# First output projection: input loads split, reordered and moved onto the sync queue (attention output, residual, norm gain and bias)

A Trainium2 kernel in Tile, reviewed for correctness before it was run.

## The reference

~~~python
import math
import jax, jax.numpy as jnp
from jax import lax
import numpy as np
D_MODEL = 1024
BATCH = 1
SEQ = 1024
DEPTH = 2
CHUNK = 64
Q_BLOCK = 128
N_MIXERS = 2
N_A = (DEPTH + 1) // 2
N_B = DEPTH // 2
MLA_HEADS = 8
MLA_NOPE = 128
MLA_ROPE = 64
MLA_V = 128
MLA_Q_RANK = 384
MLA_KV_RANK = 256
MLA_IN = MLA_Q_RANK + MLA_KV_RANK + MLA_ROPE
ROPE_THETA = 10000.0
DIFF_HEADS = 8
DIFF_HEAD_DIM = 64
DIFF_V = 2 * DIFF_HEAD_DIM
DIFF_IN = 3 * DIFF_HEADS * 2 * DIFF_HEAD_DIM
D_FF = -(-8 * D_MODEL // (3 * 256)) * 256
ALPHA = (2 * DEPTH) ** 0.25
BETA = (8 * DEPTH) ** -0.25
LN_EPS = 1e-5
RMS_EPS = 1e-6
NEG_BIG = -1e30
kernel_name = "hybrid_mla_diffattn_deepnorm_encoder"
def _layernorm(x, g, b):
    x32 = x.astype(jnp.float32)
    mu = jnp.mean(x32, axis=-1, keepdims=True)
    var = jnp.mean(jnp.square(x32 - mu), axis=-1, keepdims=True)
    y = (x32 - mu) * lax.rsqrt(var + LN_EPS) * g.astype(jnp.float32) + b.astype(jnp.float32)
    return y.astype(x.dtype)
def _rmsnorm(x, g):
    x32 = x.astype(jnp.float32)
    y = x32 * lax.rsqrt(jnp.mean(jnp.square(x32), axis=-1, keepdims=True) + RMS_EPS)
    return (y * g.astype(jnp.float32)).astype(x.dtype)
def _chunk_mask(q_start, seq):
    q_idx = q_start + jnp.arange(Q_BLOCK)
    k_idx = jnp.arange(seq)
    return (k_idx[None, :] // CHUNK) <= (q_idx[:, None] // CHUNK)
def _rope_tables(seq, dtype):
    inv_freq = ROPE_THETA ** (-jnp.arange(0, MLA_ROPE, 2, dtype=jnp.float32) / MLA_ROPE)
    ang = jnp.arange(seq, dtype=jnp.float32)[:, None] * inv_freq[None, :]
    return jnp.cos(ang).astype(dtype), jnp.sin(ang).astype(dtype)
def _apply_rope(x, cos, sin):
    x1, x2 = jnp.split(x, 2, axis=-1)
    return jnp.concatenate([x1 * cos - x2 * sin, x1 * sin + x2 * cos], axis=-1)
def _to_blocks(t, n_blocks):
    b = t.shape[0]
    t = t.reshape((b, n_blocks, Q_BLOCK) + t.shape[2:])
    return jnp.moveaxis(t, 1, 0)
def _from_blocks(t):
    t = jnp.moveaxis(t, 0, 1)
    return t.reshape((t.shape[0], t.shape[1] * t.shape[2]) + t.shape[3:])
def _mla_mixer(x, w_in, g_q, g_kv, w_uq, w_ukv, w_o):
    b, s, _ = x.shape
    h = x @ w_in
    c_q, c_kv, k_rope = jnp.split(h, [MLA_Q_RANK, MLA_Q_RANK + MLA_KV_RANK], axis=-1)
    c_q = _rmsnorm(c_q, g_q)
    c_kv = _rmsnorm(c_kv, g_kv)
    q = (c_q @ w_uq).reshape(b, s, MLA_HEADS, MLA_NOPE + MLA_ROPE)
    q_nope, q_rope = q[..., :MLA_NOPE], q[..., MLA_NOPE:]
    kv = (c_kv @ w_ukv).reshape(b, s, MLA_HEADS, MLA_NOPE + MLA_V)
    k_nope, v = kv[..., :MLA_NOPE], kv[..., MLA_NOPE:]
    cos, sin = _rope_tables(s, x.dtype)
    q_rope = _apply_rope(q_rope, cos[:, None, :], sin[:, None, :])
    k_rope = _apply_rope(k_rope, cos, sin)
    scale = (MLA_NOPE + MLA_ROPE) ** -0.5
    n_blocks = s // Q_BLOCK
    def block(args):
        i, qn_b, qr_b = args
        logits = (jnp.einsum('bqhd,bkhd->bhqk', qn_b, k_nope, preferred_element_type=jnp.float32)
                  + jnp.einsum('bqhd,bkd->bhqk', qr_b, k_rope, preferred_element_type=jnp.float32))
        logits = jnp.where(_chunk_mask(i * Q_BLOCK, s), logits * scale, NEG_BIG)
        p = jax.nn.softmax(logits, axis=-1)
        o = jnp.einsum('bhqk,bkhd->bqhd', p.astype(v.dtype), v, preferred_element_type=jnp.float32)
        return o.astype(x.dtype)
    o = lax.map(block, (jnp.arange(n_blocks), _to_blocks(q_nope, n_blocks), _to_blocks(q_rope, n_blocks)))
    o = _from_blocks(o).reshape(b, s, MLA_HEADS * MLA_V)
    return o @ w_o
def _diff_mixer(x, w_in, lam_q1, lam_k1, lam_q2, lam_k2, g_sub, w_o, lambda_init):
    b, s, _ = x.shape
    qk_w = DIFF_HEADS * 2 * DIFF_HEAD_DIM
    h = x @ w_in
    q, k, v = jnp.split(h, [qk_w, 2 * qk_w], axis=-1)
    q = q.reshape(b, s, DIFF_HEADS, 2, DIFF_HEAD_DIM)
    k = k.reshape(b, s, DIFF_HEADS, 2, DIFF_HEAD_DIM)
    v = v.reshape(b, s, DIFF_HEADS, DIFF_V)
    f32 = jnp.float32
    lam = (jnp.exp(jnp.sum(lam_q1.astype(f32) * lam_k1.astype(f32)))
           - jnp.exp(jnp.sum(lam_q2.astype(f32) * lam_k2.astype(f32))) + lambda_init)
    slopes = jnp.exp2(-8.0 * jnp.arange(1, DIFF_HEADS + 1, dtype=f32) / DIFF_HEADS)
    scale = DIFF_HEAD_DIM ** -0.5
    n_blocks = s // Q_BLOCK
    k_pos = jnp.arange(s)
    def block(args):
        i, q_b = args
        q_pos = i * Q_BLOCK + jnp.arange(Q_BLOCK)
        dist = jnp.abs(q_pos[:, None] - k_pos[None, :]).astype(f32)
        logits = jnp.einsum('bqhmd,bkhmd->bmhqk', q_b, k, preferred_element_type=f32) * scale
        logits = logits - slopes[:, None, None] * dist
        logits = jnp.where(_chunk_mask(i * Q_BLOCK, s), logits, NEG_BIG)
        p = jax.nn.softmax(logits, axis=-1)
        a = p[:, 0] - lam * p[:, 1]
        o = jnp.einsum('bhqk,bkhe->bqhe', a.astype(v.dtype), v, preferred_element_type=f32)
        return o.astype(x.dtype)
    o = lax.map(block, (jnp.arange(n_blocks), _to_blocks(q, n_blocks)))
    o = _from_blocks(o)
    o = _rmsnorm(o, g_sub) * (1.0 - lambda_init)
    return o.reshape(b, s, DIFF_HEADS * DIFF_V) @ w_o
def _swiglu(x, w_gu, w_down):
    gate, up = jnp.split(x @ w_gu, 2, axis=-1)
    return (jax.nn.silu(gate) * up) @ w_down
def setup_inputs(seed: int = 0) -> dict:
    key = jax.random.key(seed)
    ks = jax.random.split(key, 24)
    n = jax.random.normal
    f = jnp.float32
    d = D_MODEL
    return {
        "x": n(ks[0], (BATCH, SEQ, d), f),
        "mla_w_in": n(ks[1], (N_A, d, MLA_IN), f) * d ** -0.5,
        "mla_g_q": 1.0 + 0.02 * n(ks[2], (N_A, MLA_Q_RANK), f),
        "mla_g_kv": 1.0 + 0.02 * n(ks[3], (N_A, MLA_KV_RANK), f),
        "mla_w_uq": n(ks[4], (N_A, MLA_Q_RANK, MLA_HEADS * (MLA_NOPE + MLA_ROPE)), f) * MLA_Q_RANK ** -0.5,
        "mla_w_ukv": n(ks[5], (N_A, MLA_KV_RANK, MLA_HEADS * (MLA_NOPE + MLA_V)), f) * MLA_KV_RANK ** -0.5,
        "mla_w_o": n(ks[6], (N_A, MLA_HEADS * MLA_V, d), f) * (MLA_HEADS * MLA_V) ** -0.5 * BETA,
        "diff_w_in": n(ks[7], (N_B, d, DIFF_IN), f) * d ** -0.5,
        "diff_lam_q1": 0.1 * n(ks[8], (N_B, DIFF_HEAD_DIM), f),
        "diff_lam_k1": 0.1 * n(ks[9], (N_B, DIFF_HEAD_DIM), f),
        "diff_lam_q2": 0.1 * n(ks[10], (N_B, DIFF_HEAD_DIM), f),
        "diff_lam_k2": 0.1 * n(ks[11], (N_B, DIFF_HEAD_DIM), f),
        "diff_g_sub": 1.0 + 0.02 * n(ks[12], (N_B, DIFF_V), f),
        "diff_w_o": n(ks[13], (N_B, DIFF_HEADS * DIFF_V, d), f) * (DIFF_HEADS * DIFF_V) ** -0.5 * BETA,
        "ln_mix_g": 1.0 + 0.02 * n(ks[14], (DEPTH, d), f),
        "ln_mix_b": 0.02 * n(ks[15], (DEPTH, d), f),
        "ffn_w_gu": n(ks[16], (DEPTH, d, 2 * D_FF), f) * d ** -0.5,
        "ffn_w_down": n(ks[17], (DEPTH, D_FF, d), f) * D_FF ** -0.5 * BETA,
        "ln_ffn_g": 1.0 + 0.02 * n(ks[18], (DEPTH, d), f),
        "ln_ffn_b": 0.02 * n(ks[19], (DEPTH, d), f),
    }
def reference(x, mla_w_in, mla_g_q, mla_g_kv, mla_w_uq, mla_w_ukv, mla_w_o,
              diff_w_in, diff_lam_q1, diff_lam_k1, diff_lam_q2, diff_lam_k2, diff_g_sub, diff_w_o,
              ln_mix_g, ln_mix_b, ffn_w_gu, ffn_w_down, ln_ffn_g, ln_ffn_b):
    h = x
    for i in range(DEPTH):
        j = i // N_MIXERS
        if i % N_MIXERS == 0:
            mix = _mla_mixer(h, mla_w_in[j], mla_g_q[j], mla_g_kv[j], mla_w_uq[j], mla_w_ukv[j], mla_w_o[j])
        else:
            lambda_init = 0.8 - 0.6 * math.exp(-0.3 * i)
            mix = _diff_mixer(h, diff_w_in[j], diff_lam_q1[j], diff_lam_k1[j], diff_lam_q2[j], diff_lam_k2[j],
                              diff_g_sub[j], diff_w_o[j], lambda_init)
        h = _layernorm(ALPHA * h + mix, ln_mix_g[i], ln_mix_b[i])
        h = _layernorm(ALPHA * h + _swiglu(h, ffn_w_gu[i], ffn_w_down[i]), ln_ffn_g[i], ln_ffn_b[i])
    return h
_drawn_inputs = setup_inputs
def setup_inputs(seed=0):
    import zlib
    import numpy as np
    out = dict(_drawn_inputs(seed))
    spreads = {}
    factors = {'mla_g_q': 8.0, 'mla_g_kv': 8.0, 'diff_lam_k1': 8.0, 'diff_lam_q2': 8.0, 'diff_g_sub': 8.0}
    for name, (base, spread) in spreads.items():
        noise = np.random.default_rng([zlib.crc32(name.encode()), seed]).standard_normal(out[name].shape)
        drawn = base * np.exp(spread * noise) if base else spread * noise
        out[name] = __import__('jax').numpy.asarray(drawn.astype(out[name].dtype))
    for name, factor in factors.items():
        out[name] = (out[name] * factor).astype(out[name].dtype)
    return out
~~~

## The kernel before

This version passed the check below.

Parts that the change does not touch are left out, as marked.

~~~python
import itertools
import math
from contextlib import ExitStack
import concourse.bass as bass
import concourse.tile as tile
from concourse import mybir
from concourse._compat import with_exitstack
F32 = mybir.dt.float32
F32R = mybir.dt.float32r
AF = mybir.ActivationFunctionType
ALU = mybir.AluOpType
PSUM = bass.MemoryType.PSUM
DRAM = bass.MemoryType.DRAM
P = 128
S = 1024
D = 1024
NTB = S // P
KD = D // P
H = 8
RQ = 384
RKV = 256
NQ = RQ // P
NKV = RKV // P
ROPE = 64
DFF = 2816
NFF = DFF // P
ALPHA = 4.0 ** 0.25
LN_EPS = 1e-5
RMS_EPS = 1e-6
MLA_SCALE = float(192.0 ** -0.5)
LAMBDA_INIT = 0.8 - 0.6 * math.exp(-0.3)
BIGF = 3.0e38
PS_BUFS = (4, 2, 2)
PS_BUFS_A = (2, 3, 3)
PS_BUFS_B = (3, 2, 2, 1)
LAST_ORDER = (6, 7, 4, 5, 2, 3, 0, 1)
# ... lines 37 to 69 left out
):
    nc = tc.nc
    V, A, G, T = nc.vector, nc.scalar, nc.gpsimd, nc.tensor
    cp = ctx.enter_context(tc.tile_pool(name="cp", bufs=1))
    sp = ctx.enter_context(tc.tile_pool(name="sp", bufs=8))
    ident = cp.tile([P, P], F32, tag="ident", name="ident")
    ones = cp.tile([P, P], F32, tag="ones", name="ones")
    cst = cp.tile([P, 48], F32, tag="cst", name="cst")
    edge = ctx.enter_context(tc.tile_pool(name="edge", bufs=1, side="right"))
    late = edge.tile([P, 504], F32, tag="edge", name="edge")
    wp = ctx.enter_context(tc.tile_pool(name="wp", bufs=3))
    big = ctx.enter_context(tc.tile_pool(name="big", bufs=5))
    ps, ps_bufs, ps_stack = None, None, None
    def banks(name, bufs):
        nonlocal ps, ps_bufs, ps_stack
        if ps_stack is not None:
            ps_stack.close()
        ps_stack, ps_bufs = ExitStack(), bufs
        ps = ps_stack.enter_context(tc.tile_pool(name=name, bufs=1, space=PSUM, reuse_waits="tile"))
    banks("ps0", PS_BUFS_A)
    dr = ctx.enter_context(tc.tile_pool(name="dr", bufs=1, space=DRAM))
# ... lines 91 to 97 left out
    def big_tile(name, dt=F32R):
        return big.tile([P, 2, 1024], dt, tag="big", name=name)
    def ps_s(name):
        return ps.tile([P, 512], F32, tag="s", bufs=ps_bufs[0], name=name)
    def ps_m(name):
        return ps.tile([P, 512], F32, tag="m", bufs=ps_bufs[1], name=name)
    def ps_t(name):
        return ps.tile([P, 512], F32, tag="t", bufs=ps_bufs[2], name=name)
    def ps_o(name):
        return ps.tile([P, 512], F32, tag="o", bufs=ps_bufs[3], name=name) if len(ps_bufs) > 3 else ps_m(name)
# ... lines 108 to 111 left out
    def small(name, n=1):
        return sp.tile([P, 2], F32, tag="small", name=name, bufs=22)[:, :n]
    newest = {}
    def load_w(src, cols, name, hi=None, lo=None, eng=None, raw=None, after=()):
        if raw is None:
            raw = wp.tile([P, 1024], F32, tag="wr", bufs=2, name=f"r_{name}")
        nc.sync.dma_start(raw[:, :cols], src)
        if hi is None:
            hi = wp.tile([P, 1024], F32R, tag="wh", name=f"h_{name}")
            lo = wp.tile([P, 1024], F32R, tag="wl", name=f"l_{name}")
        i = A.copy(hi[:, :cols], raw[:, :cols])
        j = (eng or G).tensor_tensor(lo[:, :cols], raw[:, :cols], f32(hi[:, :cols]), ALU.subtract)
        for k, key in zip((i, j), after):
            behind(k.ins, newest[key])
        return hi, lo
    def load_pairs(src, name):
        raw = wp.tile([P, 1024], F32, tag="wr", bufs=2, name=f"r_{name}")
        nc.sync.dma_start(raw, src)
        rows = []
        for i, tag in enumerate(("wh", "wl")):
            t = wp.tile([P, 2, 2, 256], F32R, tag=tag, name=f"{tag[1]}_{name}")
# ... lines 133 to 145 left out
    def bcast_row(pool, src, n, name, tag, eng=None):
        t = pool.tile([P, n], F32, tag=tag, name=name, bufs=1)
        (eng or nc.gpsimd).dma_start(t, src.partition_broadcast(P))
        return t
    def behind(i, j):
        tc.add_manual_dep(
# ... lines 152 to 155 left out
    def layer_norm(z, sums, junk, y, g, b, name, dst):
# ... lines 157 to 173 left out
        nc.sync.dma_start(dst, y)
        return squares[0].ins, centred.ins
    def to_xT(y, xT, tb, name, where):
        hf, c = tb // 4, (tb % 4) * P
# ... lines 178 to 186 left out
    def new_xT(pool, name):
        t = {
            (p, hf): pool.tile([P, KD, 512], F32R, tag=f"xT{p}{hf}", name=f"xT{p}{hf}_{name}")
# ... lines 190 to 192 left out
    def softmax_block(lp, q_pass, s_bias, i, scale, name):
# ... lines 194 to 196 left out
        l = lp.tile([P, 1024], F32, tag="l", name=f"l_{name}")
# ... lines 198 to 207 left out
        sm = small(f"sm_{name}")
        newest["exp"] = A.activation(l[:, :n], l[:, :n], AF.Exp, bias=mx, scale=-1.0, accum_out=sm).ins
        r = small(f"r_{name}")
        V.reciprocal(r, sm)
        return l, r
    def transpose_block(ptp, pts, l, i, name):
        qc = (i % 2) * P
        for jq in range(i // 4 + 1):
# ... lines 216 to 220 left out
            for jp in range(2 * jq, 2 * jq + (nj + 1) // 2):
                n = min(2, i + 1 - 2 * jp)
                if i % 2 == 0:
                    pts[jp] = ptp.tile([P, 2, 2, 256], F32R, tag="pt", name=f"pt_{name}_{jp}")
                src = pt[:, (jp % 2) * 256:(jp % 2) * 256 + n * P].rearrange("p (j q) -> p j q", j=n)
                hv, lv = (pts[jp][:, a, :n, qc:qc + P] for a in range(2))
                newest["hi"] = A.copy(hv, src).ins
                newest["lo"] = V.tensor_tensor(lv, src, f32(hv), ALU.subtract).ins
    def pv_group(pts, g, v_of, name):
        po = ps_o(f"o_{name}").rearrange("p (a q) -> p a q", a=2)
# ... lines 231 to 237 left out
        return po
    def attention(score, turn, mix, fill, la, hp):
        blocks = [(h, i) for h in range(H - 1) for i in range(NTB)] + [(H - 1, i) for i in LAST_ORDER]
        for fn in fill.get(-1, ()):
            fn()
        for b in range(la):
            score(*blocks[b])
        for b, (h, i) in enumerate(blocks):
            if b and i % 2 == 0:
                mix(blocks[b - 1][0], blocks[b - 1][1] // 2)
            if b + la < len(blocks):
                with tc.high_priority(hp[0]):
                    score(*blocks[b + la])
            with tc.high_priority(hp[1]):
                turn(h, i)
            for fn in fill.get(b, ()):
                fn()
        mix(blocks[-1][0], blocks[-1][1] // 2)
    def of_load(of, o_dram, tb):
        src = o_dram[tb // 2][:, :, (tb % 2) * P:(tb % 2) * P + P]
        return nc.sync.dma_start(of, src.rearrange("h p q -> p h q")).ins
    def out_proj(side, w_o, o_dram, x_src, x_dst, lng, lnb, xo, first):
        with tc.tile_pool(name="op0", bufs=2, side=side, reuse_waits="tile") as pool:
            g = bcast_row(pool, lng, D, "mg0", "g")
            b = bcast_row(pool, lnb, D, "mb0", "b")
            wo = []
            for h in range(H):
                dst = ()
                if h in (0, 1, 2, 3, 7):
                    t = big_tile(f"wo0_{h}")
                    dst = (t[:, 0], t[:, 1])
                elif h == 6:
                    t = pool.tile([P, 2, D], F32R, tag=f"wo{h}", name=f"wo0_{h}", bufs=1)
                    dst = (t[:, 0], t[:, 1])
                wo.append(load_w(w_o[h], 1024, f"wo0_{h}", *dst, after=("hi", "scale") if h > 5 else ()))
            prev = None
            for tb in LAST_ORDER:
                nm = f"a0_{tb}"
                of, loaded = first, None
                if prev is not None:
                    of = pool.tile([P, H, P], F32, tag="of", name=f"of_{nm}", bufs=2)
                    loaded = of_load(of, o_dram, tb)
                ot = pool.tile([P, 2, D], F32R, tag="oh", name=f"oh_{nm}").rearrange("p a (h q) -> p a h q", h=H)
                oh, ol = ot[:, 0], ot[:, 1]
                for hs in (slice(0, 4), slice(4, 8)):
                    i = A.copy(oh[:, hs], of[:, hs])
                    j = V.tensor_tensor(ol[:, hs], of[:, hs], f32(oh[:, hs]), ALU.subtract)
                    if prev is None:
                        behind(i.ins, newest["hi"])
                        behind(j.ins, newest["lo"])
                zy = pool.tile([P, 2, D], F32, tag="zy", name=f"zy_{nm}")
                z, y = zy[:, 0], zy[:, 1]
                i = nc.sync.dma_start(z, x_src[tb * P:(tb + 1) * P, :]).ins
                if loaded is not None:
                    behind(i, loaded)
                sums = small(f"sum_{nm}", 2)
                junk = []
                for nh in range(2):
                    c = slice(nh * 512, nh * 512 + 512)
                    m = (ps_m if nh == 0 else ps_t)(f"zp_{nm}_{nh}")
                    junk.append(m)
                    mm3(m, [(oh[:, h, :], ol[:, h, :], wo[h][0][:, c], wo[h][1][:, c]) for h in range(H)])
                    V.scalar_tensor_tensor(
                        z[:, c], z[:, c], ALPHA, m, ALU.mult, ALU.add, accum_out=sums[:, nh:nh + 1]
                    )
                if tb == LAST_ORDER[-1]:
                    y = big_tile(f"y_{nm}", F32)[:, 0]
                layer_norm(z, sums, junk, y, g, b, nm, x_dst[tb * P:(tb + 1) * P, :])
                if prev is not None:
                    raw_x(prev[1], xo, prev[0], f"a0_{prev[0]}")
                prev = (tb, y)
        return lambda: raw_x(prev[1], xo, prev[0], f"a0_{prev[0]}")
    class OutProj:
        HEADS = H - 2
        def __init__(self, side, w_dr, o_dram, o_here, x_src, x_dst, scale):
            self.st = ExitStack()
            self.pool = self.st.enter_context(tc.tile_pool(name="op1", bufs=2, side=side, reuse_waits="tile"))
            self.o_dram, self.o_here, self.x_src, self.x_dst, self.scale = o_dram, o_here, x_src, x_dst, scale
            self.oh, self.z, self.sums, self.m = {}, {}, {}, {}
            def pooled(tag, name):
                return self.pool.tile([P, 2, D], F32R, tag=tag, name=name, bufs=1)
            def wo_load(h):
# ... lines 320 to 322 left out
                else:
                    wo[h] = [wp.tile([P, D], F32R, tag=f"w{p}", name=f"w{p}o1_{h}") for p in "hl"]
                    for p in range(2):
                        nc.sync.dma_start(f32(wo[h][p]), w_dr[h][:, p])
            a, b = LAST_ORDER[:2]
            wo = self.wo = {}
            self.oh_b = pooled("oh", f"oh_a1_{b}")
            for h in (3, 4, 5):
                wo[h] = pooled(f"wo{h}", f"wo1_{h}")
            of = [self.of_tile(tb) for tb in (a, b)]
            for h in (0, 1, 2):
                wo[h] = pooled(f"wo{h}", f"wo1_{h}")
            self.of(a, of[0])
            wo_load(0)
            wo_load(1)
            wo_load(2)
            self.of(b, of[1])
            wo_load(3)
            self.z_load(a)
# ... lines 342 to 346 left out
        def of_tile(self, tb):
            return self.pool.tile([P, self.HEADS, P], F32, tag="of", name=f"of_a1_{tb}")
        def of(self, tb, of):
            nm, n = f"a1_{tb}", self.HEADS
            src = self.o_dram[tb // 2][:n, :, (tb % 2) * P:(tb % 2) * P + P]
            nc.sync.dma_start(of, src.rearrange("h p q -> p h q"))
            first = tb in LAST_ORDER[:2]
            if tb == LAST_ORDER[0]:
                hl = [wp.tile([P, D], F32R, tag=f"w{p}", name=f"o{p}_{nm}") for p in "hl"]
            elif first:
                hl = [self.oh_b[:, p] for p in range(2)]
            else:
                t = big_tile(f"oh_{nm}")
                hl = [t[:, p] for p in range(2)]
            self.oh[tb] = [t.rearrange("p (h q) -> p h q", h=H) for t in hl]
            self.split(tb, slice(0, n), of)
        def z_load(self, tb):
            nm = f"a1_{tb}"
            if tb in LAST_ORDER[:2]:
                z = wp.tile([P, D], F32, tag="wr", name=f"z_{nm}", bufs=2)
                self.z[tb] = (z, z)
            else:
                zy = big_tile(f"zy_{nm}", F32)
                self.z[tb] = (zy[:, 0], zy[:, 1])
            nc.sync.dma_start(self.z[tb][0], self.x_src[tb * P:(tb + 1) * P, :])
            self.sums[tb] = small(f"sum_{nm}", 2)
        def split(self, tb, hs, o):
            oh, ol = (t[:, hs] for t in self.oh[tb])
            i = A.activation(oh, o, AF.Copy, scale=self.scale)
            j = V.scalar_tensor_tensor(ol, o, self.scale, f32(oh), ALU.mult, ALU.subtract)
            if tb in LAST_ORDER[2:4] and hs.start == 0:
                behind(i.ins, newest["hi"])
                behind(j.ins, newest["lo"])
        def product(self, tb, nh, heads, stop):
            if (tb, nh) not in self.m:
                where = ps_t if (nh and tb not in LAST_ORDER[:2]) or (tb, heads[0]) == (LAST_ORDER[1], self.HEADS) else ps_m
                self.m[tb, nh] = where(f"zp_a1_{tb}_{nh}_{heads[0]}")
            m, c = self.m[tb, nh], slice(nh * 512, nh * 512 + 512)
            oh, ol = self.oh[tb]
            start = heads[0] in (0, self.HEADS) and not (heads[0] and tb not in LAST_ORDER[:2])
            for h in heads:
                for a, w in ((oh, 0), (oh, 1), (ol, 0)):
                    T.matmul(
                        m, a[:, h, :], self.wo[h][w][:, c], start=(start and h == heads[0] and a is oh and w == 0),
                        stop=(stop and h == heads[-1] and a is ol), skip_group_check=True,
                    )
        def added(self, tb, nh, scale, last):
# ... lines 394 to 403 left out
        def late(self, tb):
            self.split(tb, slice(self.HEADS, H), self.o_here(tb))
            first = tb in LAST_ORDER[:2]
            for nh in range(2):
                self.product(tb, nh, range(self.HEADS if first else 0, H), True)
                self.added(tb, nh, 1.0 if first else ALPHA, True)
        def rest(self, lng, lnb, xo):
            gb = big_tile("gb1", F32)
            for i, src in enumerate((lng, lnb)):
                nc.gpsimd.dma_start(gb[:, i], src.partition_broadcast(P))
            prev = None
            for tb in LAST_ORDER:
                if tb not in LAST_ORDER[:2]:
                    self.of(tb, self.of_tile(tb))
                    self.z_load(tb)
                if tb != LAST_ORDER[0]:
                    self.late(tb)
                z, y = self.z[tb]
                layer_norm(z, self.sums[tb], [self.m[tb, nh] for nh in range(2)], y, gb[:, 0], gb[:, 1],
                           f"a1_{tb}", self.x_dst[tb * P:(tb + 1) * P, :])
                if prev is not None:
                    raw_x(self.z[prev][1], xo, prev, f"a1_{prev}")
                prev = tb
# ... lines 427 to 444 left out
    def new_x(pools, name):
        xo = {}
        for kh in range(2):
            xo[kh, 0] = [
                pools[0].tile([P, 4, 512], F32R, tag=f"x{p}{kh}", name=f"x{p}{kh}_{name}", bufs=1) for p in "hl"
            ]
        for tag, pool, keys in (("ra", pools[1], ((1, 0), (1, 1))), ("rb", pools[2], ((0, 0), (0, 1)))):
            for kh, th in keys:
                xo["r", kh, th] = pool.tile([P, 4, 512], F32, tag=tag, name=f"xr{kh}{th}_{name}", bufs=2)
        return xo
    def split(dst, src, eng):
        hi, lo = dst
        return A.copy(hi, src).ins, eng.tensor_tensor(lo, src, f32(hi), ALU.subtract).ins
    turns = {"op": 0}
    def op_unit(src, eng, name, tags=("wh", "wl"), pool=None):
# ... lines 460 to 462 left out
        t = where.tile([P, 2, 512], F32R, tag=tag, name=f"op_{name}", bufs=6 if pool is where else 3)
# ... lines 464 to 467 left out
    def ffn(side, xo, xst, pending, layer, x_src, x_dst, lng, lnb, next_x):
        nm = f"f{layer}"
        h_dr = [dr.tile([7, P, 4, 512], F32, name=f"h_dr{layer}_{g}") for g in range(3)]
        xst[2].close()
        st = ExitStack()
        pool = st.enter_context(tc.tile_pool(name=f"ff{layer}", bufs=1, side=side, reuse_waits="tile"))
        pool4 = st.enter_context(tc.tile_pool(name=f"ft{layer}", bufs=1, side=swap(side), reuse_waits="tile"))
# ... lines 475 to 478 left out
        pg_dr = dr.tile([npre // 2, P, 4, 512], F32, name=f"pg_dr{layer}")
        def p1g0(n):
            t, i = (tmp[n], 2) if n in tmp and n > 1 else (pg[n // 2], 2 * (n % 2))
            return t[:, i], t[:, i + 1]
        def product(o, w, x, first):
            for k in range(4):
                kc = slice(k * P, (k + 1) * P)
                for a, b in ((0, 0), (0, 1), (1, 0)):
                    T.matmul(
                        o, w[:, a, kc], x[b][:, k, :], start=(first and k == 0 and (a, b) == (0, 0)),
                        stop=(k == 3 and a == 1), skip_group_check=True,
                    )
# ... lines 491 to 495 left out
        def load_pre(n, eng):
            if n % 2 == 0:
                pg[n // 2] = big_tile(f"pg{layer}_{n}", F32).rearrange("p a (b c) -> p (a b) c", b=2)
            t = wp.tile([P, 2, 512], F32, tag="wr", name=f"gp{layer}_{n}", bufs=2)
# ... lines 500 to 503 left out
        def prepare(n, pr):
            if n not in begun:
                begun.add(n)
                load(n + 1)
# ... lines 508 to 510 left out
            if pr == ("5" if n < 2 else "6"):
                i = V.tensor_tensor(a21, a21, a22, ALU.add).ins
                if n < 2:
                    behind(i, fourth[1])
            if pr == ("3" if n < 2 else "6"):
                V.tensor_tensor(a11, a21, a11, ALU.subtract)
# ... lines 517 to 519 left out
            if pr == "7":
                s3 = wp.tile([P, 2, 512], F32, tag="wr", name=f"s3_{layer}_{n}", bufs=2)[:, 0]
# ... lines 522 to 528 left out
        def consume(n, pr):
# ... lines 530 to 549 left out
            else:
                if pr == "6":
                    acc[n, "b"] = ps_m(f"gb{nm_}")
                    if n < npre:
                        new_tmp(n)
# ... lines 555 to 576 left out
        def new_tmp(n):
# ... lines 578 to 580 left out
            tmp[n] = pool_a.tile([P, 4, 512], F32, tag="ra", name=f"tmp{layer}_{n}", bufs=2)
            if 1 < n < npre:
                nc.sync.dma_start(tmp[n][:, 2:4], pg_dr[n // 2][:, 2 * (n % 2):2 * (n % 2) + 2])
        def activations(n, u2, u3, p1, g0, after=()):
            j, kh = n // 2, n % 2
            i = A.activation(u2, u2, AF.Silu).ins
            for k in after[:1]:
                behind(i, k)
            if n == NFF - 1:
                i = V.tensor_tensor(p1, p1, acc[n, "b"], ALU.add).ins
                behind(i, after[1])
            if kh == 0:
                hp[j] = big_tile(f"hp{layer}_{j}", F32).rearrange("p a (b c) -> p (a b) c", b=2)
            i = V.tensor_tensor(hp[j][:, kh], g0, p1, ALU.mult).ins
            for k in after[1:]:
                behind(i, k)
            V.tensor_tensor(hp[j][:, 3 - kh], u2, u3, ALU.mult)
            if kh:
# ... lines 599 to 624 left out
        for key, where in (("t2", pool), ("t1", pool), ("b22", pool), ("t3", pool), ("t4", pool4)):
            xs[key] = [
                where.tile([P, 4, 512], F32R, tag=f"{key}{p}", name=f"{key}{p}_{nm}") for p in "hl"
            ]
        def part(key, k, src, eng, after=()):
            for i, j in zip(split([t[:, k] for t in xs[key]], src[:, k], eng), after):
                behind(i, j)
        stream = [(n, pr) for n in range(2) for pr in "53"]
        for n in range(NFF):
# ... lines 634 to 637 left out
        def second(key, dst, a, b, eng, after=()):
            for k in range(4):
                i = V.tensor_tensor(dst[:, k], a[:, k], b[:, k], ALU.subtract).ins
                for _, j in after:
                    behind(i, j)
# ... lines 643 to 671 left out
        pool = st.enter_context(tc.tile_pool(name=f"fd{layer}", bufs=1, side=side, reuse_waits="tile"))
        stx = ExitStack()
        poolh = stx.enter_context(tc.tile_pool(name=f"fh{layer}", bufs=2, side=swap(side), reuse_waits="tile"))
        poolx = stx.enter_context(tc.tile_pool(name=f"fx{layer}", bufs=1, side=swap(side), reuse_waits="tile"))
# ... lines 676 to 679 left out
        tt = {
            j: poolx.tile([P, 2, 512], F32, tag=f"tt{j}", name=f"tt{layer}_{j}")
# ... lines 682 to 689 left out
        def from_h(s, name, tags=tags):
            for gi, (j0, j1) in enumerate(groups):
                r = poolh.tile([P, 4, 512], F32, tag="rawh", name=f"rh{layer}_{name}_{gi}")
# ... lines 693 to 734 left out
        def t4():
            for j, r in enumerate(w_block(1, lo_half, "t4")):
# ... lines 737 to 744 left out
                t = poolx.tile([P, 2, 512], F32R, tag=f"tt{j}", name=f"wt4{layer}_{j}")
# ... lines 746 to 748 left out
                yield t
        def step(o, h, w, tb, first, last, after=None):
            c = slice(tb * P, (tb + 1) * P)
            for a, b_ in ((0, 0), (0, 1), (1, 0)):
# ... lines 753 to 758 left out
            return i
        def whole(o, hs, ws, first, together=1):
            held = []
            for j, (h, w) in enumerate(zip(hs, ws)):
# ... lines 763 to 785 left out
        for tb in range(4):
            z[tb] = pool.tile([P, D], F32, tag="zd", name=f"z{layer}_{tb}", bufs=4)
# ... lines 788 to 797 left out
        for tb in range(4, 8):
            z[tb] = pool.tile([P, D], F32, tag="zu", name=f"z{layer}_{tb}", bufs=4)
# ... lines 800 to 836 left out
        new, rest, normed = None, [], []
        if next_x is None:
            hs, ws = [], []
            for h, w in zip(from_h(2, "4"), t4()):
# ... lines 841 to 845 left out
            for t in range(2, 4):
                for j in range(2, 11):
                    i = step(y4[t], hs[j], ws[j], t, False, j == 10, i)
            ys = [big_tile(f"y_{nm}_{i}", F32) for i in range(2)]
            order = []
            def on_v(i):
                if order:
                    behind(i.ins, order[-1])
                order.append(i.ins)
            y = [ys[t // 2][:, t % 2] for t in range(4)]
            nmu, rs = ([small(f"{k}_{nm}_{t}") for t in range(4)] for k in ("nmu", "rs"))
            nm2, ssq = ([small(f"{k}_{nm}_{t}", 2) for t in range(4)] for k in ("nm2", "ssq"))
            between = [small(f"bt_{nm}_{t}", 2) for t in range(4)]
            def squares(t, k, junk, after=None):
                half = (lo_half, hi_half)[k]
                c = slice(k, k + 1)
                on_v(V.tensor_scalar(nm2[t][:, c], sums[t][:, c], sums[t][:, c], -1.0 / (32 * D), ALU.add, ALU.mult))
                i = A.activation(
                    junk, z[t][:, half], AF.Square, bias=nm2[t][:, c], scale=1.0 / 32, accum_out=ssq[t][:, c],
                ).ins
                if after is not None:
                    behind(i, after)
            def add(t):
                on_v(V.scalar_tensor_tensor(
# ... lines 870 to 876 left out
            def centred(t, k=None):
                c = slice(0, D) if k is None else (lo_half, hi_half)[k]
                on_v(V.scalar_tensor_tensor(y[t][:, c], z[t][:, c], nmu[t], g[:, c], ALU.add, ALU.mult))
            def scale(t):
                e = between[t][:, 1:2]
                ve = small(f"ve_{nm}_{t}")
                on_v(V.tensor_scalar(ve, ssq[t][:, 0:1], e, LN_EPS, ALU.add, ALU.add))
                G.tensor_tensor(rs[t], ve, mhalf[:, 0:1], ALU.pow)
# ... lines 885 to 907 left out
        else:
            gb = big_tile(f"gb_{nm}", F32)
            for i, src in enumerate((lng, lnb)):
                nc.gpsimd.dma_start(gb[:, i], src.partition_broadcast(P))
            whole(y4, from_h(2, "4", ("o",)), t4(), False)
            stx.close()
            new = next_x()
            with tc.high_priority(60):
                for t in range(4, 8):
                    to_xT(z[t], new, t, f"{nm}_{t}", (ps_s, ps_s))
            yb = [big_tile(f"y_{nm}_{i}", F32) for i in range(2)]
            junk = wp.tile([P, 2, 512], F32, tag="wr", name=f"junk_{nm}", bufs=2)
            for t in range(4):
# ... lines 921 to 925 left out
            for t in range(4):
                y = yb[t // 2][:, t % 2]
                normed.append(layer_norm(
                    y, sums[t], [junk[:, 0], junk[:, 1]], y, gb[:, 0], gb[:, 1], f"{nm}_{t}",
                    x_dst[t * P:(t + 1) * P, :],
                ))
                rest.append(lambda t=t, y=y: to_xT(y, new, t, f"{nm}_{t}", (ps_t, ps_s)))
        st.close()
        return new, rest, normed
    spin(8, "spin0")
    o_dr = [[dr.tile([H, P, 256], F32, name=f"o_dr{l}_{g}") for g in range(4)] for l in range(2)]
    zero_dr = dr.tile([P, 512], F32, name="zero_dr")
    wo_dr = [dr.tile([P, 2, D], F32, name=f"wo_dr{h}") for h in range(H)]
    xs_dr = [dr.tile([S, D], F32, name=f"xs_dr{l}") for l in range(3)]
    lat4 = [[big_tile(f"c{p}{hf}").rearrange("p a (b t) -> p (a b) t", b=2) for hf in range(2)] for p in range(2)]
    fst = ExitStack()
    firstp = fst.enter_context(tc.tile_pool(name="of0", bufs=1, reuse_waits="tile"))
    ast = ExitStack()
    krp = ast.enter_context(tc.tile_pool(name="krp", bufs=1))
    lat2 = [big_tile("ck_hi"), krp.tile([P, 2, S], F32R, tag="cklo", name="ck_lo")]
    kr1, kr2 = lat2[0][:, 1], lat2[1][:, 1]
    ba, cos, sin = (krp.tile([P, S], F32, tag=t, name=t) for t in ("ba", "cos", "sin"))
# ... lines 948 to 951 left out
    with tc.tile_pool(name="a0", bufs=2, side="right") as pool:
        xs, win = {}, []
        def load_x(tb, i=0, n=1):
            if tb not in xs:
                xs[tb] = (
                    pool.tile([P, D], F32R, tag="xh", name=f"xh{tb}", bufs=3),
                    pool.tile([P, D], F32R, tag="xl", name=f"xl{tb}", bufs=3),
                    pool.tile([P, D], F32, tag="x", name=f"x_{tb}", bufs=3),
# ... lines 960 to 965 left out
        def load_w_in(k):
            hi = pool.tile([P, 704], F32R, tag=f"wih{k}", name=f"wih{k}", bufs=1)
            lo = pool.tile([P, 704], F32R, tag=f"wil{k}", name=f"wil{k}", bufs=1)
            raw = pool.tile([P, 704], F32, tag="wraw", name=f"wraw{k}", bufs=5)
# ... lines 970 to 983 left out
        nc.sync.dma_start(ident, c_ident)
        gq = bcast_row(pool, g_q, RQ, "gq", "gq", nc.sync)
        gk = bcast_row(pool, g_kv, RKV, "gk", "gk", nc.sync)
        kt = pool.tile([P, NTB, P], F32, tag="kt", name="kt", bufs=1)
        nc.sync.dma_start(kt, c_krope)
# ... lines 989 to 1001 left out
        def latents(tb, hq, hk):
# ... lines 1003 to 1011 left out
            cn = pool.tile([P, 768], F32, tag="cn", name=f"cn{tb}")
            ra = pool.tile([P, 64], F32, tag="ra", name=f"ra{tb}")
            rb = pool.tile([P, 64], F32, tag="rb", name=f"rb{tb}")
# ... lines 1015 to 1049 left out
    def load_late():
        nc.sync.dma_start(gs, g_sub)
        for t, src in zip(lv, (lam_q1, lam_k1, lam_q2, lam_k2)):
            nc.sync.dma_start(t, src.partition_broadcast(P))
    def make_late():
        V.tensor_scalar(gs, gs, 1.0 - LAMBDA_INIT, None, ALU.mult)
# ... lines 1056 to 1061 left out
    with ast as st:
        pool = st.enter_context(tc.tile_pool(name="a1", bufs=2, reuse_waits="tile"))
        vp = st.enter_context(tc.tile_pool(name="a1v", bufs=12, side="right", reuse_waits="tile"))
        lp = st.enter_context(tc.tile_pool(name="a1l", bufs=4, side="right", reuse_waits="tile"))
        ptp = st.enter_context(tc.tile_pool(name="a1p", bufs=5, side="right", reuse_waits="tile"))
        vt, qr, qn, kn, wts, lt, pts = {}, {}, {}, {}, {}, {}, {}
        def q_rope(pr, hf):
# ... lines 1069 to 1076 left out
            ra = pool.tile([P, 512], F32, tag="qra", name=f"qra{pr}_{hf}", bufs=1)
            rb = pool.tile([P, 512], F32, tag="qrb", name=f"qrb{pr}_{hf}", bufs=1)
# ... lines 1079 to 1082 left out
            q0 = pool.tile([P, 512], F32R, tag="qr0", name=f"qr0_{pr}_{hf}", bufs=3)
            q1 = pool.tile([P, 512], F32R, tag="qr1", name=f"qr1_{pr}_{hf}", bufs=3)
# ... lines 1085 to 1090 left out
        def values(pr, tb):
# ... lines 1092 to 1098 left out
            vh = vp.tile([P, 256], F32R, tag="vh", name=f"vh{pr}_{tb}")
            vl = vp.tile([P, 256], F32R, tag="vl", name=f"vl{pr}_{tb}")
# ... lines 1101 to 1103 left out
        def q_nope(h, hf):
# ... lines 1105 to 1111 left out
            qh = pool.tile([P, 512], F32R, tag="qh", name=f"qh{h}_{hf}", bufs=3)
            ql = pool.tile([P, 512], F32R, tag="ql", name=f"ql{h}_{hf}", bufs=3)
# ... lines 1114 to 1116 left out
        def k_nope(h, hf):
            wh, wl = wts["h", h]
            if hf == 0:
                kn[h] = tuple(pool.tile([P, S], F32R, tag=f"kn{p}", name=f"kn{p}_{h}") for p in range(2))
# ... lines 1121 to 1131 left out
        def score_a(h, i):
# ... lines 1133 to 1139 left out
            n = (i + 1) * P
            newest["scale"] = G.tensor_scalar(l[:, :n], l[:, :n], r, 1.0, ALU.mult, ALU.mult).ins
            lt[h, i] = l
        def turn_a(h, i):
            transpose_block(ptp, pts.setdefault((h, i // 2), {}), lt.pop((h, i)), i, f"a{h}_{i}")
        def mix_a(h, g):
            hc = slice((h % 2) * P, (h % 2) * P + P)
            po = pv_group(pts.pop((h, g)), g, lambda j: tuple(v[:, hc] for v in vt[h // 2, j]), f"a{h}_{g}")
            ob = vp.tile([P, 256], F32, tag="ob", name=f"ob{h}_{g}", bufs=2)
            V.tensor_reduce(ob, po.rearrange("p a q -> p q a"), mybir.AxisListType.X, ALU.add)
            nc.sync.dma_start(o_dr[0][g][h], ob)
        fill = {}
        def at(slot, fn, *args):
# ... lines 1153 to 1164 left out
                at(b + 2, q_rope, h // 2, 0)
                for slot, tb in ((3, 0), (4, 1), (6, 2), (7, 3), (8, 4), (8, 5), (9, 6), (11, 7)):
                    at(b + slot, values, h // 2, tb)
                at(b + 7, q_rope, h // 2, 1)
            at(b + 1, q_nope, h, 0)
            at(b + 2, k_nope, h, 0)
            at(b + 5, split_wo, h - 1)
            at(b + (6 if h < H - 1 else 4), q_nope, h, 1)
            at(b + (7 if h < H - 1 else 5), k_nope, h, 1)
        at(8 * H - 20, split_wo, H - 1)
        at(10, load_late)
        at(12, make_late)
        def store_zeros():
            t = wp.tile([P, 1024], F32R, tag="wl", name="zeros")
            A.copy(t[:, :512], ba[:, :512])
            nc.sync.dma_start(zero_dr, f32(t[:, :512]))
        at(14, store_zeros)
        first_of = firstp.tile([P, H, P], F32, tag="of", name="of_first")
        at(8 * H - 5, of_load, first_of, o_dr[0], LAST_ORDER[0])
        attention(score_a, turn_a, mix_a, fill, 2, (0, 0))
    banks("ps2", PS_BUFS)
    def x_pools(name, side):
        stacks = [ExitStack() for _ in range(3)]
        pools = [
            x.enter_context(tc.tile_pool(name=f"{n}{name}", bufs=1, side=side, reuse_waits="tile"))
            for x, n in zip(stacks, ("xo", "xa", "xb"))
        ]
        return new_x(pools, name), stacks + [pools[1]]
    xst, wts = ExitStack(), {}
    def next_x():
        pool = xst.enter_context(tc.tile_pool(name="xp0", bufs=1, side="right", reuse_waits="tile"))
        wts["v", 0] = [w for kh in range(2) for w in load_pairs(w_b_v[0, kh], f"wbv0_{kh}")]
        return new_xT(pool, "f0")
    xo, stacks = x_pools("m0", "right")
    pending = out_proj("left", w_o_a, o_dr[0], x, xs_dr[0], ln_mix_g[0], ln_mix_b[0], xo,
                       first_of)
    fst.close()
    xT, rest, normed = ffn("left", xo, stacks, pending, 0, xs_dr[0], xs_dr[1], ln_ffn_g[0], ln_ffn_b[0], next_x)
    banks("ps3", PS_BUFS_B)
    with ExitStack() as st:
        lp = st.enter_context(tc.tile_pool(name="b1l", bufs=5, reuse_waits="tile"))
        pool = st.enter_context(tc.tile_pool(name="b1", bufs=2, reuse_waits="tile"))
        ptp = st.enter_context(tc.tile_pool(name="b1p", bufs=4, reuse_waits="tile"))
        bb = pool.tile([P, S], F32, tag="bb", name="bb", bufs=1)
# ... lines 1209 to 1214 left out
        q_lo = [qt[1][:, 1]] + [pool.tile([P, S], F32R, tag=f"ql{j}", name=f"ql{j}", bufs=1) for j in range(2)]
# ... lines 1216 to 1219 left out
        def values_b(pr, tb):
            if ("v", pr) not in wts:
                wts["v", pr] = [
                    w for kh in range(2) for w in load_pairs(w_b_v[pr, kh], f"wbv{pr}_{kh}")
# ... lines 1224 to 1232 left out
            vh = pool.tile([P, 256], F32R, tag="vh", name=f"bvh{pr}_{tb}", bufs=10)
            vl = pool.tile([P, 256], F32R, tag="vl", name=f"bvl{pr}_{tb}", bufs=10)
# ... lines 1235 to 1238 left out
            vt[pr, tb] = (vh, vl)
            return i.ins
        def proj_b(h, which, hf):
            if (which, h) not in wts:
                wts[which, h] = load_w(w_b_qk[h, which], 1024, f"wb{h}_{which}")
            wh, wl = wts[which, h]
# ... lines 1245 to 1293 left out
        def norm_b(h, g0=0, g1=4):
            t = lp.tile([P, S], F32, tag="l", name=f"sq{h}_{g0}")
# ... lines 1296 to 1299 left out
        def norm_b2(h, g0=0, g1=4):
# ... lines 1301 to 1310 left out
            if h < H - 2:
                for g in range(g0, g1):
                    nc.sync.dma_start(o_dr[1][g][h], o_rows(h, g))
        fill = {}
        def at(slot, fn, *args):
# ... lines 1316 to 1319 left out
        def first_values():
            for tb in range(4, 8):
                out_of_banks = values_b(0, tb)
                if tb < 7:
                    for i in normed[tb - 3]:
                        behind(i, out_of_banks)
        at(-1, first_values)
        at(-1, rest[0])
# ... lines 1328 to 1349 left out
        at(8 * H - 3, norm_b2, H - 1, 2, 3)
        first, second = LAST_ORDER[:2]
        proj = []
        def begin_out():
            xst.close()
            proj.append(OutProj("right", wo_dr, o_dr[1], last_rows, xs_dr[1], xs_dr[2], gs))
        b = 8 * (H - 1) - 2
        at(b - 1, begin_out)
        for slot, what, args in (
            (2, "early", (first, (0, 1))), (3, "early", (first, (2, 3))), (4, "early", (first, (4, 5))),
            (6, "early", (second, (0, 1, 2))), (7, "early", (second, (3, 4, 5))),
            (8, "late", (first,)),
        ):
            at(b + slot, lambda what, *a: getattr(proj[0], what)(*a), what, *args)
# ... lines 1364 to 1371 left out
def kernel(**inputs):
# ... lines 1373 to 1441 left out
    for name, v in arrays.items():
        v = cc(v)
        dram[f"in_{name}"] = v
        args.append(nc.dram_tensor(f"in_{name}", v.shape, mybir.dt.from_np(v.dtype), kind="ExternalInput").ap())
    args.append(nc.dram_tensor("out_0_dram", (S, D), F32, kind="ExternalOutput").ap())
# ... lines 1447 to 1451 left out
~~~

## The change

The change shortens the wait between the first attention layer and its output projection. Heads 0 to 6 of the first token block are fetched while attention is still on its last head, so only head 7 is left to load when the projection starts. The two 1024-wide layer-norm rows move from the gpsimd queue to the sync queue and are issued behind the early attention and residual loads, so that they do not compete with the first block's data. Ordering edges keep each residual load behind its attention load.

~~~diff
--- before.py
+++ after.py
@@ -252,15 +252,14 @@
                 turn(h, i)
             for fn in fill.get(b, ()):
                 fn()
         mix(blocks[-1][0], blocks[-1][1] // 2)
-    def of_load(of, o_dram, tb):
-        src = o_dram[tb // 2][:, :, (tb % 2) * P:(tb % 2) * P + P]
-        return nc.sync.dma_start(of, src.rearrange("h p q -> p h q")).ins
+    def of_load(of, o_dram, tb, h0=0, h1=H):
+        src = o_dram[tb // 2][h0:h1, :, (tb % 2) * P:(tb % 2) * P + P]
+        return nc.sync.dma_start(of[:, h0:h1], src.rearrange("h p q -> p h q")).ins
     def out_proj(side, w_o, o_dram, x_src, x_dst, lng, lnb, xo, first):
         with tc.tile_pool(name="op0", bufs=2, side=side, reuse_waits="tile") as pool:
-            g = bcast_row(pool, lng, D, "mg0", "g")
-            b = bcast_row(pool, lnb, D, "mb0", "b")
+            g, b = (pool.tile([P, D], F32, tag=t, name=f"m{t}0", bufs=1) for t in "gb")
             wo = []
             for h in range(H):
                 dst = ()
                 if h in (0, 1, 2, 3, 7):
@@ -272,12 +271,12 @@
                 wo.append(load_w(w_o[h], 1024, f"wo0_{h}", *dst, after=("hi", "scale") if h > 5 else ()))
             prev = None
             for tb in LAST_ORDER:
                 nm = f"a0_{tb}"
-                of, loaded = first, None
+                of, h0 = first, H - 1
                 if prev is not None:
-                    of = pool.tile([P, H, P], F32, tag="of", name=f"of_{nm}", bufs=2)
-                    loaded = of_load(of, o_dram, tb)
+                    of, h0 = pool.tile([P, H, P], F32, tag="of", name=f"of_{nm}", bufs=2), 0
+                before = of_load(of, o_dram, tb, h0)
                 ot = pool.tile([P, 2, D], F32R, tag="oh", name=f"oh_{nm}").rearrange("p a (h q) -> p a h q", h=H)
                 oh, ol = ot[:, 0], ot[:, 1]
                 for hs in (slice(0, 4), slice(4, 8)):
                     i = A.copy(oh[:, hs], of[:, hs])
@@ -286,11 +285,13 @@
                         behind(i.ins, newest["hi"])
                         behind(j.ins, newest["lo"])
                 zy = pool.tile([P, 2, D], F32, tag="zy", name=f"zy_{nm}")
                 z, y = zy[:, 0], zy[:, 1]
-                i = nc.sync.dma_start(z, x_src[tb * P:(tb + 1) * P, :]).ins
-                if loaded is not None:
-                    behind(i, loaded)
+                loaded = nc.sync.dma_start(z, x_src[tb * P:(tb + 1) * P, :]).ins
+                behind(loaded, before)
+                if tb == LAST_ORDER[1]:
+                    for t, v in ((g, lng), (b, lnb)):
+                        behind(nc.sync.dma_start(t, v.partition_broadcast(P)).ins, loaded)
                 sums = small(f"sum_{nm}", 2)
                 junk = []
                 for nh in range(2):
                     c = slice(nh * 512, nh * 512 + 512)
@@ -1179,9 +1180,9 @@
             A.copy(t[:, :512], ba[:, :512])
             nc.sync.dma_start(zero_dr, f32(t[:, :512]))
         at(14, store_zeros)
         first_of = firstp.tile([P, H, P], F32, tag="of", name="of_first")
-        at(8 * H - 5, of_load, first_of, o_dr[0], LAST_ORDER[0])
+        at(8 * H - 7, of_load, first_of, o_dr[0], LAST_ORDER[0], 0, H - 1)
         attention(score_a, turn_a, mix_a, fill, 2, (0, 0))
     banks("ps2", PS_BUFS)
     def x_pools(name, side):
         stacks = [ExitStack() for _ in range(3)]
~~~

## The check

The check is the build for the chip, then a run in the instruction-level simulator with its race detector on. The run must end, and the outputs must be finite and agree with the reference within bounds. The ways it can end:

A. it passes
B. a data race: two accesses to the same memory (SBUF, PSUM or DRAM) that nothing orders, a PSUM bank conflict among them
C. a semaphore race: a wait that different increments can meet, or an increment or clear that is not ordered with a wait and can change what the wait sees
D. deadlock or hang: instructions wait on each other for ever, whether the build finds the cycle, the simulator stops, or the run times out
E. NaN or inf turns up in an output or on the way
F. wrong values: finite, but they differ from the reference by more than the check allows
G. a read of memory that was never written or still holds another tile's data, or an access out of bounds
H. the build refuses the kernel: no space, an operand or instruction that the hardware rules do not allow, or a check of the builder such as low-precision accumulation
I. the chip stops the program with an error

## The review, before the run

**Least trusted place: `g` and `b` in `out_proj`.** Before the change, `bcast_row(pool, lng, D, "mg0", "g")` and its twin allocated and filled both tiles ahead of the loop. Now they are only allocated: `g, b = (pool.tile([P, D], F32, tag=t, name=f"m{t}0", bufs=1) for t in "gb")`. The only writes sit inside the loop under `if tb == LAST_ORDER[1]:`.

`LAST_ORDER` is `(6, 7, 4, 5, 2, 3, 0, 1)`, so the writes are traced in the second trip, tb = 7.

Trip by trip:
- Trip 0, tb = 6: `of_load` for head 7, the splits, the z load, two `mm3`, then `layer_norm(z, sums, junk, y, g, b, nm, ...)`. The guard is false, so nothing has written `g` or `b`.
- Trip 1, tb = 7: the two `partition_broadcast` DMAs are traced, then the second `layer_norm`.

Only `raw_x` is delayed by a trip, through `prev`; `layer_norm` is not. It returns `squares[0].ins, centred.ins` and issues `nc.sync.dma_start(dst, y)`, so its instructions are created at the call. The body is partly elided. The last FFN's own `centred` multiplies by `g[:, c]`, and the call passes both rows as operands, so block 6's norm reads them.

Dependencies follow traced order. Block 6's reads therefore have no producer, and the later DMA becomes a write-after-read that waits for them. The edge `behind(..., loaded)` only places the DMA later; nothing can move it ahead of that read.

The `op0` pool opens after the attention pools closed, so its bytes were never written for these tiles or belong to earlier tiles. The simulator refuses a read of either. The builder might object sooner, because a tile receives its slot at its first write and here a read comes first. If the read waits for a slot while the write waits for the read, that would show as a deadlock. The root fault is the same read before write.

**Early part load of `first_of`: safe.** Slot `8 * H - 7` is 57. Head 6, group 3 covers blocks 54 and 55, and its `mix` runs at b = 56. All of heads 0 to 6 in `o_dr[0][3]` are therefore stored in traced order before the load. Head 7, group 3 is mixed at b = 58, after slot 57, and that load stops at `H - 1`.

**Head 7 remainder: safe.** In trip 0 `h0 = H - 1` with default `h1 = H`, so `of[:, 7:8]` takes `[7:8, :, 0:128]`. It is traced after the store at b = 58. The two loads write disjoint slices covering all eight heads before `A.copy(oh[:, hs], of[:, hs])`.

**Later blocks: safe.** `h0 = 0` loads all heads into a two-slot `of` tag as before. Group 0, needed last, is mixed at the end of `attention`, ahead of `out_proj`.

**Shapes and queue: safe.** Destination `[P, h1 - h0, P]` matches the rearranged source. A broadcast row on the sync queue already appears with `gq` and `gk`, and there is no cast.

**Ordering edges: no cycle of their own.** `behind(loaded, before)` and the gain loads behind `loaded` follow traced order on one queue. Block 6's norm does not depend on block 7.

**Space, PSUM and numerics: unchanged.** Tags and sizes of `g` and `b` are the same. No bank use, accumulation flag or arithmetic differs.

Chances: A 4%, B 1%, C 1%, D 8%, E 6%, F 2%, G 70%, H 7%, I 1%.

Forecast: G

## The result

The version read memory that it had not written, or went out of bounds.

~~~text
RuntimeError: Attempt to read data for sbuf tensor mg0_4404 (id: 732) accessed memory that's potentially conflicting with
  - ck_lo_122 (line 946, id: 15)
~~~

## The repair

A later version passed the same check. Against the failing version:

~~~diff
--- before.py
+++ after.py
@@ -282,19 +282,19 @@
                     i = A.copy(oh[:, hs], of[:, hs])
                     j = V.tensor_tensor(ol[:, hs], of[:, hs], f32(oh[:, hs]), ALU.subtract)
                     if prev is None:
                         behind(i.ins, newest["hi"])
                         behind(j.ins, newest["lo"])
                 zy = pool.tile([P, 2, D], F32, tag="zy", name=f"zy_{nm}")
                 z, y = zy[:, 0], zy[:, 1]
                 loaded = nc.sync.dma_start(z, x_src[tb * P:(tb + 1) * P, :]).ins
                 behind(loaded, before)
-                if tb == LAST_ORDER[1]:
+                if prev is None:
                     for t, v in ((g, lng), (b, lnb)):
                         behind(nc.sync.dma_start(t, v.partition_broadcast(P)).ins, loaded)
                 sums = small(f"sum_{nm}", 2)
                 junk = []
                 for nh in range(2):
                     c = slice(nh * 512, nh * 512 + 512)
                     m = (ps_m if nh == 0 else ps_t)(f"zp_{nm}_{nh}")
                     junk.append(m)
                     mm3(m, [(oh[:, h, :], ol[:, h, :], wo[h][0][:, c], wo[h][1][:, c]) for h in range(H)])
~~~

## Why

The fault lies in the guard around the loads of `g` and `b`. The version before filled both rows through `bcast_row` ahead of the loop. The changed version only declares them with `g, b = (pool.tile([P, D], F32, tag=t, name=f"m{t}0", bufs=1) for t in "gb")`. It writes them inside the loop under `if tb == LAST_ORDER[1]:`.

`LAST_ORDER` is `(6, 7, 4, 5, 2, 3, 0, 1)`, so `LAST_ORDER[1]` is 7 and the guard is first true in the second trip. The order in the code is as follows:

1. First trip, tb = 6: the guard is false, and the trip goes on to `layer_norm(z, sums, junk, y, g, b, nm, ...)`.
2. Second trip, tb = 7: the two `partition_broadcast` loads into `g` and `b` are issued, then that block's `layer_norm`.

The norm of block 6 therefore consumes gain and bias rows for which no earlier write exists. Dependencies follow the order in which the code issues instructions. The later load becomes a write that must wait for that read, not the read's producer.

The tool message fits. With `t = "g"` the name `f"m{t}0"` is `mg0`, and the refused read is of `mg0_4404`. The other tile in the message, `ck_lo_122`, is the `krp` tile `krp.tile([P, 2, S], F32R, tag="cklo", name="ck_lo")`. The `krp` pool is entered on `ast`, which closes at the end of the first attention layer. `out_proj` then opens `op0`, and the message shows that `mg0` lies over bytes last held by `ck_lo`. With no write through `mg0` yet, those bytes still belong to the old tile, and the simulator refuses the read.

The repair changes one line, to `if prev is None:`. `prev` starts as `None` and is set by `prev = (tb, y)` at the end of the first trip, so the guard is now true in the first trip only. Both loads then stand before the first `layer_norm`, and every later norm reads rows already written. `bufs=1`, with one tile per tag, keeps them in place for all eight trips.

This is a cure and not a silencing. The read now has a real producer, which Tile orders before it, and block 6 is normalised with the intended rows. The line with `behind(..., loaded)` stays, but it now places the row loads behind block 6's residual load, where the failing version placed them behind block 7's.

The rest of the change has nothing to do with the failure. The repaired version keeps the head range in `of_load`, the early load at `8 * H - 7`, the one-head remainder, the edge `behind(loaded, before)` and the move to the sync queue, and it passed.

Some points remain open. The body of `layer_norm` is left out, so the instruction that made the refused read is not visible. The message does not name a trip; the first is inferred, because from the second trip on the loads precede the norm. `mb0` has the same defect by the same lines, but the message stops at `mg0`. How the builder placed `mg0` although its first read precedes its first write in the code is not shown either.

## On a chip

It would do harm: block 6's norm would take as gain whatever bytes lie there, here old `ck_lo` data, and the correct rows would arrive only after that read, so those 128 rows of `xs_dr[0]` would be finite or not but wrong. This rests on the code order and the tool message; it was not run on a chip.

## The review in hindsight

The review named both the cause and the letter. The deciding step was to walk the loop by its real values: "Trip 0, tb = 6: ... The guard is false, so nothing has written `g` or `b`." It also checked that `layer_norm` is not delayed by a trip as `raw_x` is, which removed one way the guard could have been right.

It left open whether the bytes were "never written for these tiles or belong to earlier tiles". The message settles that as the latter. Even without a memory map, the printed code shows that `krp` closes with `ast` before `op0` opens, which made a reused region the likelier case.

The possible earlier objection by the builder, or a deadlock over the slot, did not occur as the first failure. The review kept both as minor chances. The parts it marked as safe, among them slot 57 against the mix at b = 58 and the ordering edges, are kept in the version that passed, save that the gain and bias loads there follow block 6's residual load instead of block 7's.

## What to carry to other kernels

When a load is moved from ahead of a loop into it under a condition, work out the trip in which the condition is first true and compare it with the trip of the first reader. A dependency tracker that follows code order turns a load placed after its reader into a write that waits for the read. Ordering edges that hold a load back do nothing to supply an earlier reader. In a pool that takes over a closed pool's space, such a read can find an old tile's bytes, as `mg0` found those of `ck_lo`.
